# Differential attention stage: V stored entirely as high/low pairs, score PSUM tiles widened to two banks with one evacuation per pair, and the output-projection scratch pools laid out again

A Trainium2 kernel in Tile, reviewed for correctness before it was run.

## The reference

~~~python
import math
import jax, jax.numpy as jnp
from jax import lax
import numpy as np
D_MODEL = 1024
BATCH = 1
SEQ = 2048
DEPTH = 1
CTX_LEN = 256
GRID_W = 64
EPS = 1e-6
MIX_WIDTH = D_MODEL
GLA_WIDTH = MIX_WIDTH // 2
DIFF_WIDTH = MIX_WIDTH - GLA_WIDTH
GLA_HEADS = 4
GLA_DV = GLA_WIDTH // GLA_HEADS
GLA_DK = GLA_DV // 2
GLA_QK = GLA_HEADS * GLA_DK
GLA_GATE_RANK = 16
GLA_GATE_NORM = 16.0
GLA_CHUNK = 64
DIFF_HEADS = 4
DIFF_DV = DIFF_WIDTH // DIFF_HEADS
DIFF_DH = DIFF_DV // 2
ROPE_BASE = 10000.0
ROPE_AXIS_DIM = DIFF_DH // 2
Q_BLOCK = 128
FFN_HIDDEN = ((8 * D_MODEL // 3 + 255) // 256) * 256
IN_SIZES = (GLA_QK, GLA_QK, GLA_WIDTH, GLA_WIDTH, 2 * GLA_GATE_RANK, DIFF_WIDTH, DIFF_WIDTH, DIFF_WIDTH)
W_IN_COLS = sum(IN_SIZES)
kernel_name = "hymba_gla_diffattn_dit_block"
def rmsnorm(x, g):
    xf = x.astype(jnp.float32)
    y = xf * lax.rsqrt(jnp.mean(xf * xf, axis=-1, keepdims=True) + EPS)
    return (y * g.astype(jnp.float32)).astype(x.dtype)
def modulate(x, g, shift, scale):
    return rmsnorm(x, g) * (1 + scale) + shift
def split_heads(t, n_heads):
    b, n, _ = t.shape
    return t.reshape(b, n, n_heads, -1).transpose(0, 2, 1, 3)
def merge_heads(t):
    b, h, n, d = t.shape
    return t.transpose(0, 2, 1, 3).reshape(b, n, h * d)
def adaln_params(cond, w_mod, b_mod):
    return jnp.split(jax.nn.silu(cond) @ w_mod + b_mod, 6, axis=-1)
def axial_rope_tables(n_tokens):
    rows = n_tokens // GRID_W
    t = jnp.arange(rows * GRID_W)
    row = (t // GRID_W).astype(jnp.float32)
    col = (t % GRID_W).astype(jnp.float32)
    n_freq = ROPE_AXIS_DIM // 2
    inv_freq = ROPE_BASE ** (-jnp.arange(n_freq, dtype=jnp.float32) / n_freq)
    ang = jnp.stack([row[:, None] * inv_freq, col[:, None] * inv_freq], axis=1)
    return jnp.cos(ang), jnp.sin(ang)
def apply_axial_rope(x, cos, sin):
    xr = x.reshape(x.shape[:-1] + (2, 2, ROPE_AXIS_DIM // 2))
    x1, x2 = xr[..., 0, :], xr[..., 1, :]
    cs = cos[:, None].astype(x.dtype)
    sn = sin[:, None].astype(x.dtype)
    out = jnp.stack([x1 * cs - x2 * sn, x2 * cs + x1 * sn], axis=-2)
    return out.reshape(x.shape)
def project(h, w_in):
    points = np.cumsum(IN_SIZES)[:-1].tolist()
    return jnp.split(h @ w_in, points, axis=-1)
def gla_inputs(parts, gate_up, gate_bias):
    gq, gk, gv, gr, gdown = parts[:5]
    q = split_heads(gq, GLA_HEADS) * (GLA_DK ** -0.5)
    k = split_heads(gk, GLA_HEADS)
    v = split_heads(gv, GLA_HEADS)
    down = gdown.astype(jnp.float32).reshape(gdown.shape[:-1] + (2, GLA_GATE_RANK))
    logits = jnp.einsum('bnzr,zrk->bnzk', down, gate_up.astype(jnp.float32)) + gate_bias.astype(jnp.float32)
    log_alpha = jax.nn.log_sigmoid(logits) / GLA_GATE_NORM
    g_f = split_heads(log_alpha[:, :, 0], GLA_HEADS)
    g_b = split_heads(log_alpha[:, :, 1], GLA_HEADS)
    return q, k, v, gr, g_f, g_b
def gla_chunk_scan(q, k, v, g, s0):
    b, h, n, dk = q.shape
    dv = v.shape[-1]
    nc = n // GLA_CHUNK
    def chunks(t):
        return jnp.moveaxis(t.astype(jnp.float32).reshape(b, h, nc, GLA_CHUNK, t.shape[-1]), 2, 0)
    mask = jnp.tril(jnp.ones((GLA_CHUNK, GLA_CHUNK), dtype=bool))
    def step(state, inp):
        qc, kc, vc, gc = inp
        cum = jnp.cumsum(gc, axis=2)
        o_inter = jnp.einsum('bhcd,bhde->bhce', qc * jnp.exp(cum), state)
        rel = cum[:, :, :, None, :] - cum[:, :, None, :, :]
        decay = jnp.exp(jnp.where(mask[:, :, None], rel, -jnp.inf))
        attn = jnp.einsum('bhid,bhjd,bhijd->bhij', qc, kc, decay)
        o = o_inter + jnp.einsum('bhij,bhje->bhie', attn, vc)
        last = cum[:, :, -1:, :]
        state = jnp.exp(last[:, :, 0, :, None]) * state + jnp.einsum('bhcd,bhce->bhde', kc * jnp.exp(last - cum), vc)
        return state, o
    s_final, o = lax.scan(step, s0, (chunks(q), chunks(k), chunks(v), chunks(g)))
    o = jnp.moveaxis(o, 0, 2).reshape(b, h, n, dv)
    return s_final, o.astype(v.dtype)
def gla_bidir(q, k, v, g_f, g_b, s0_f, s0_b):
    flip = lambda t: jnp.flip(t, axis=2)
    s_f, o_f = gla_chunk_scan(q, k, v, g_f, s0_f)
    s_b, o_b = gla_chunk_scan(flip(q), flip(k), flip(v), flip(g_b), s0_b)
    return s_f, s_b, o_f + flip(o_b)
def gla_merge(o, r, norm_g):
    return merge_heads(rmsnorm(o, norm_g)) * jax.nn.silu(r)
def diff_qkv(parts, q_norm_g, k_norm_g):
    dq, dk, dv = parts[5:]
    b, n, _ = dq.shape
    q = rmsnorm(dq.reshape(b, n, DIFF_HEADS, 2, DIFF_DH).transpose(0, 2, 1, 3, 4), q_norm_g)
    k = rmsnorm(dk.reshape(b, n, DIFF_HEADS, 2, DIFF_DH).transpose(0, 2, 1, 3, 4), k_norm_g)
    v = split_heads(dv, DIFF_HEADS)
    return q, k, v
def diff_attend(q, k_all, v_all, lam):
    b, h, n = q.shape[:3]
    nb = n // Q_BLOCK
    q_blocks = jnp.moveaxis(q.reshape(b, h, nb, Q_BLOCK, 2, DIFF_DH), 2, 0)
    def one_block(qb):
        s = jnp.einsum('bhqcd,bhkcd->bhcqk', qb, k_all).astype(jnp.float32) * (DIFF_DH ** -0.5)
        p = jax.nn.softmax(s, axis=-1)
        a = (p[:, :, 0] - lam.astype(jnp.float32) * p[:, :, 1]).astype(v_all.dtype)
        return jnp.einsum('bhqk,bhkd->bhqd', a, v_all)
    o = lax.map(one_block, q_blocks)
    return jnp.moveaxis(o, 0, 2).reshape(b, h, n, DIFF_DV)
def diff_merge(o, norm_g, lam_init):
    return merge_heads(rmsnorm(o, norm_g) * (1.0 - lam_init))
def swiglu(h, w_in, w_out):
    gate, up = jnp.split(h @ w_in, 2, axis=-1)
    return (jax.nn.silu(gate) * up) @ w_out
def setup_inputs(seed: int = 0) -> dict:
    key = jax.random.key(seed)
    ks = jax.random.split(key, 20)
    f32 = jnp.float32
    nrm = lambda k, shape, s: jax.random.normal(k, shape, f32) * s
    return {
        "x": nrm(ks[0], (BATCH, SEQ, D_MODEL), 1.0),
        "c": nrm(ks[1], (BATCH, D_MODEL), 1.0),
        "ctx": nrm(ks[2], (BATCH, CTX_LEN, D_MODEL), 1.0),
        "c_ctx": nrm(ks[3], (D_MODEL,), 1.0),
        "w_mod": nrm(ks[4], (DEPTH, D_MODEL, 6 * D_MODEL), 0.5 * D_MODEL ** -0.5),
        "b_mod": nrm(ks[5], (DEPTH, 6 * D_MODEL), 0.01),
        "norm1_g": 1.0 + nrm(ks[6], (DEPTH, D_MODEL), 0.02),
        "w_in": nrm(ks[7], (DEPTH, D_MODEL, W_IN_COLS), D_MODEL ** -0.5),
        "gla_gate_up": nrm(ks[8], (DEPTH, 2, GLA_GATE_RANK, GLA_QK), GLA_GATE_RANK ** -0.5),
        "gla_gate_bias": nrm(ks[9], (DEPTH, 2, GLA_QK), 0.1),
        "gla_norm_g": 1.0 + nrm(ks[10], (DEPTH, GLA_DV), 0.02),
        "diff_q_norm_g": 1.0 + nrm(ks[11], (DEPTH, DIFF_DH), 0.02),
        "diff_k_norm_g": 1.0 + nrm(ks[12], (DEPTH, DIFF_DH), 0.02),
        "diff_lambda_q": nrm(ks[13], (DEPTH, 2, DIFF_DH), 0.1),
        "diff_lambda_k": nrm(ks[14], (DEPTH, 2, DIFF_DH), 0.1),
        "diff_norm_g": 1.0 + nrm(ks[15], (DEPTH, DIFF_DV), 0.02),
        "w_out": nrm(ks[16], (DEPTH, MIX_WIDTH, D_MODEL), MIX_WIDTH ** -0.5),
        "norm2_g": 1.0 + nrm(ks[17], (DEPTH, D_MODEL), 0.02),
        "w_ffn_in": nrm(ks[18], (DEPTH, D_MODEL, 2 * FFN_HIDDEN), D_MODEL ** -0.5),
        "w_ffn_out": nrm(ks[19], (DEPTH, FFN_HIDDEN, D_MODEL), FFN_HIDDEN ** -0.5),
    }
def reference(x, c, ctx, c_ctx, w_mod, b_mod, norm1_g, w_in, gla_gate_up, gla_gate_bias, gla_norm_g,
              diff_q_norm_g, diff_k_norm_g, diff_lambda_q, diff_lambda_k, diff_norm_g, w_out, norm2_g,
              w_ffn_in, w_ffn_out):
    b = x.shape[0]
    cos, sin = axial_rope_tables(x.shape[1])
    zero_state = jnp.zeros((b, GLA_HEADS, GLA_DK, GLA_DV), jnp.float32)
    for l in range(DEPTH):
        lam_init = 0.8 - 0.6 * math.exp(-0.3 * l)
        lam = (jnp.exp(jnp.sum(diff_lambda_q[l, 0] * diff_lambda_k[l, 0]))
               - jnp.exp(jnp.sum(diff_lambda_q[l, 1] * diff_lambda_k[l, 1])) + lam_init)
        sh1, sc1, gt1, sh2, sc2, gt2 = [m[:, None, :] for m in adaln_params(c, w_mod[l], b_mod[l])]
        csh1, csc1, cgt1, csh2, csc2, cgt2 = adaln_params(c_ctx, w_mod[l], b_mod[l])
        pc = project(modulate(ctx, norm1_g[l], csh1, csc1), w_in[l])
        qg_c, kg_c, vg_c, r_c, gf_c, gb_c = gla_inputs(pc, gla_gate_up[l], gla_gate_bias[l])
        s_f, s_b, og_c = gla_bidir(qg_c, kg_c, vg_c, gf_c, gb_c, zero_state, zero_state)
        qd_c, kd_c, vd_c = diff_qkv(pc, diff_q_norm_g[l], diff_k_norm_g[l])
        px = project(modulate(x, norm1_g[l], sh1, sc1), w_in[l])
        qg, kg, vg, r, gf, gb = gla_inputs(px, gla_gate_up[l], gla_gate_bias[l])
        _, _, og = gla_bidir(qg, kg, vg, gf, gb, s_f, s_b)
        qd, kd, vd = diff_qkv(px, diff_q_norm_g[l], diff_k_norm_g[l])
        qd = apply_axial_rope(qd, cos, sin)
        kd = apply_axial_rope(kd, cos, sin)
        od = diff_attend(qd, jnp.concatenate([kd_c, kd], axis=2), jnp.concatenate([vd_c, vd], axis=2), lam)
        mix = jnp.concatenate([gla_merge(og, r, gla_norm_g[l]), diff_merge(od, diff_norm_g[l], lam_init)], axis=-1) @ w_out[l]
        x = x + gt1 * mix
        x = x + gt2 * swiglu(modulate(x, norm2_g[l], sh2, sc2), w_ffn_in[l], w_ffn_out[l])
        if l < DEPTH - 1:
            od_c = diff_attend(qd_c, kd_c, vd_c, lam)
            mix_c = jnp.concatenate([gla_merge(og_c, r_c, gla_norm_g[l]), diff_merge(od_c, diff_norm_g[l], lam_init)], axis=-1) @ w_out[l]
            ctx = ctx + cgt1 * mix_c
            ctx = ctx + cgt2 * swiglu(modulate(ctx, norm2_g[l], csh2, csc2), w_ffn_in[l], w_ffn_out[l])
    return x
_drawn_inputs = setup_inputs
def setup_inputs(seed=0):
    import zlib
    import numpy as np
    out = dict(_drawn_inputs(seed))
    spreads = {}
    factors = {'ctx': 4.672,
     'b_mod': 4.206,
     'norm1_g': 8.0,
     'gla_gate_bias': 8.0,
     'gla_norm_g': 8.0,
     'diff_q_norm_g': 8.0,
     'diff_k_norm_g': 8.0,
     'diff_lambda_q': 8.0,
     'diff_lambda_k': 8.0,
     'diff_norm_g': 8.0,
     'norm2_g': 8.0}
    for name, (base, spread) in spreads.items():
        noise = np.random.default_rng([zlib.crc32(name.encode()), seed]).standard_normal(out[name].shape)
        drawn = base * np.exp(spread * noise) if base else spread * noise
        out[name] = __import__('jax').numpy.asarray(drawn.astype(out[name].dtype))
    for name, factor in factors.items():
        out[name] = (out[name] * factor).astype(out[name].dtype)
    return out
~~~

## The kernel before

This version passed the check below.

Parts that the change does not touch are left out, as marked.

~~~python
import math
from contextlib import ExitStack
import numpy as np
import concourse.bass as bass
import concourse.tile as tile
from concourse import mybir
from concourse.masks import make_identity
from concourse._compat import with_exitstack
F32 = mybir.dt.float32
F32R = mybir.dt.float32r
AF = mybir.ActivationFunctionType
ALU = mybir.AluOpType
AX = mybir.AxisListType
PSUM = bass.MemoryType.PSUM
DRAM = bass.MemoryType.DRAM
P = 128
D = 1024
KT = 8
SEQ = 2048
CTX = 256
NK = SEQ + CTX
NG = NK // 256
NT = SEQ // P
HID = 2816
NH = HID // P
EPS = 1e-6
LAM_INIT = 0.8 - 0.6 * math.exp(-0.3 * 0)
GCOLS = 1568
NS, NTB, NO = 4, 3, 1
GA, GB, EQB, DEFER = 2, 5, 2, 4
ORD0, ORD1 = (4, 5, 6, 7, 3, 2, 1, 0), (0, 1, 2, 3, 4, 5, 6, 7)
AHEAD, EARLY = 3, 6
PREP, MOD = (0, 7, 13), (1, 8, 10, 12, 14)
BKP, BX, TLAG, MT = (7, 15, 23, 31), 42, 18, (2, 10, 18, 24, 44)
FIRST, LAST = (4,), (4,)
CD, LAG, LOOK = 4, 12, 2
MS = {mybir.EngineType.PE}
BKL = (3, 6, 9, 12)
PB, VFP = 6, (0, 3)
CSPLIT = ((2, 0, 1152), (2, 1152, 2304))
WPOOL = (0,)
VF = tuple(t for t in range(NK // P) if t % 6 in VFP)
VH = tuple(t for t in range(NK // P) if t not in VF)
LEVELS = (1, 2, 4, 8, 16, 32, 64)
@with_exitstack
def dit_block(ctx: ExitStack, tc: tile.TileContext, x, c, cx, c_ctx, w_mod, b_mod, norm1_g, w_in, gate_up,
# ... lines 47 to 49 left out
    V, S, T, G = nc.vector, nc.scalar, nc.tensor, nc.gpsimd
    ST, LR, SR = nc.sync, nc.sync, nc.sync
# ... lines 52 to 57 left out
    const = ctx.enter_context(tc.tile_pool(name="const", bufs=1))
    dram = ctx.enter_context(tc.tile_pool(name="dram", bufs=1, space=DRAM))
    def dtile(name, shape, dt=F32):
        return dram.tile(list(shape), dt, name=name, tag=name)
    def ctile(name, shape, dt=F32):
        return const.tile(list(shape), dt, name=name, tag=name)
    def f(ap):
        return ap.bitcast(F32)
    def mul(o, a, b, eng=None):
        (eng or V).tensor_tensor(out=o, in0=a, in1=b, op=ALU.mult)
    def add(o, a, b, eng=None):
        (eng or V).tensor_tensor(out=o, in0=a, in1=b, op=ALU.add)
    def sub(o, a, b, eng=None):
        return (eng or V).tensor_tensor(out=o, in0=a, in1=b, op=ALU.subtract)
    def split(hi, lo, src):
        return S.activation(hi, src, AF.Copy), sub(lo, src, f(hi))
# ... lines 74 to 90 left out
    Tall = ctile("Tall", [P, NT + 2, 4])
    sb_d = dtile("sb", [64, 512])
    dgain = ctile("dgain", [P, 1])
    gbias = cols[:, 49:53]
# ... lines 95 to 101 left out
    glagain = ctile("glagain", [P, P])
    gt_d = [dtile("gt1", [P, D]), dtile("gt2", [P, D])]
    hd = [(dtile(f"hdh{g}", [P, KT, 256], F32R), dtile(f"hdl{g}", [P, KT, 256], F32R)) for g in range(NG)]
    rs_d = [dtile(f"rs{t}", [P, 512]) for t in range(NT)]
    qi_d = [dtile(f"qi{t}", [P, 512]) for t in range(NT)]
    oi_d = [dtile(f"oi{t}", [P, 512]) for t in range(NT)]
    su_d = [(dtile(f"sf{t}", [64, 512]), dtile(f"ub{t}", [64, 512])) for t in range(NT)]
    q_d = [dtile(f"q{u}", [P, 4, SEQ], F32R) for u in "hl"]
    k_d = [dtile(f"k{u}", [P, 4, NK], F32R) for u in "hl"]
    v_d = {"f": dtile("vf", [P, len(VF), 512]), "h": dtile("vh", [P, len(VH), 512], F32R),
           "l": dtile("vl", [P, len(VH), 512], F32R)}
    md_d = [[dtile(f"md{h}_{t}", [P, P]) for t in range(NT)] for h in range(4)]
    x1_d = [dtile(f"x1_{t}", [P, D]) for t in range(NT)]
    h2_d = [[dtile(f"h2_{k}{b}", [P, 4, 512]) for b in range(2)] for k in range(2)]
    act_d = [[dtile(f"act{h}{b}", [P, 4, NH, P]) for b in range(2)] for h in range(2)]
    def rms_rstd(pool, ss, n, width, nm):
        sd = pool.tile([P, width], F32, name=nm + "_sd", tag=nm + "_sd")
        S.activation(sd, ss, AF.Sqrt, bias=eps_t, scale=1.0 / n)
        rs = pool.tile([P, width], F32, name=nm + "_rs", tag=nm + "_rs")
        V.reciprocal(rs, sd)
        return rs
    def modulated(xin, pool, psp, Ac, Bc, dest, done=None, hb=2):
        xn = []
        for t in range(2):
            n_t = pool.tile([P, D], F32, name="xn", tag="xn")
            ss = pool.tile([P, 1], F32, name="ss", tag="ss")
            S.activation(n_t, xin[t], AF.Square, accum_out=ss)
            rs = rms_rstd(pool, ss, D, 1, "n")
            V.tensor_scalar(out=n_t, in0=xin[t], scalar1=rs, scalar2=None, op0=ALU.mult)
            xn.append(n_t)
        yield
        for kp in range(KT // 2):
            ps = psp.tile([P, 2, 256], F32, name="tp", tag="tp")
            ht = pool.tile([P, 2, 256], F32, name="ht", tag="ht", bufs=hb)
            hi, lo = dest(kp)
            for j in range(2):
                k = 2 * kp + j
                for t in range(2):
                    T.transpose(ps[:, j, t * P:(t + 1) * P], xn[t][:, k * P:(k + 1) * P], ident)
            for j in range(2):
                k = 2 * kp + j
                V.tensor_scalar(out=ht[:, j, :], in0=ps[:, j, :], scalar1=Ac[:, k:k + 1], scalar2=Bc[:, k:k + 1],
                                op0=ALU.mult, op1=ALU.add)
            split(hi, lo, ht)
            if done is not None:
                done(kp, hi, lo)
            yield
    with ExitStack() as st:
        wsa = st.enter_context(tc.tile_pool(name="s12a", bufs=1, reuse_waits="tile"))
        hsh = st.enter_context(tc.tile_pool(name="s12h", bufs=2, reuse_waits="tile"))
        wsb = st.enter_context(tc.tile_pool(name="s12b", bufs=1, reuse_waits="tile"))
        st1 = st.enter_context(ExitStack())
        wp = st1.enter_context(tc.tile_pool(name="s1w", bufs=1, reuse_waits="tile"))
        wk = st1.enter_context(tc.tile_pool(name="s1k", bufs=2, reuse_waits="tile"))
        raw = st1.enter_context(tc.tile_pool(name="s1r", bufs=2, reuse_waits="tile"))
        ps_mm = st1.enter_context(tc.tile_pool(name="s1mm", bufs=4, space=PSUM, reuse_waits="tile"))
        ps_tp = st1.enter_context(tc.tile_pool(name="s1tp", bufs=2, space=PSUM, reuse_waits="tile"))
        ps_t4 = st1.enter_context(tc.tile_pool(name="s1t4", bufs=2, space=PSUM, reuse_waits="tile"))
        crow = wp.tile([16, P], F32, name="crow")
        load(crow[0:8, :], c.rearrange("o (k p) -> (o k) p", p=P))
        load(crow[8:16, :], c_ctx.rearrange("(k p) -> k p", p=P))
        rows = wp.tile([69, P], F32, name="rows")
        xin0 = []
        for t in range(2):
            xt = wk.tile([P, D], F32, name="xt", tag="xt")
# ... lines 167 to 169 left out
        psr = ps_tp.tile([P, 2, 256], F32, name="tp", tag="tp")
        T.transpose(psr[:, 0, 0:16], crow, ident[0:16, 0:16])
        V.tensor_copy(cols[:, 0:16], psr[:, 0, 0:16])
        cch = wp.tile([P, KT, 2], F32R, name="cch")
        ccl = wp.tile([P, KT, 2], F32R, name="ccl")
        split(cch, ccl, cc)
        pmod = [ps_mm.tile([P, 512], F32, name="mm", tag="mm") for _ in range(4)]
        for k in range(KT):
# ... lines 178 to 185 left out
            if k % 4 < 2:
                wm = raw.tile([P, 2 * D], F32, name="wr", tag="wr")
            else:
                tag_ = ("hh", "hl")[k % 2]
                wm = hsh.tile([P, 2 * D], F32, name=tag_, tag=tag_)
# ... lines 191 to 193 left out
            wmh = pool_.tile([P, 2 * D], F32R, name=f"wh{u}", tag=f"wh{u}")
            wml = pool_.tile([P, 2 * D], F32R, name=f"wl{u}", tag=f"wl{u}")
# ... lines 196 to 200 left out
        psr = ps_tp.tile([P, 2, 256], F32, name="tp", tag="tp")
# ... lines 202 to 204 left out
        psc = ps_tp.tile([P, 2, 256], F32, name="tp", tag="tp")
        pscv = psc[:, 0, 0:32].rearrange("p (u k s) -> p u s k", u=2, s=2)
        for j in range(4):
            modr = wk.tile([2, 512], F32, name="w", tag="w", bufs=3)
# ... lines 209 to 215 left out
        def load_w(tag, o0, n, rows_=False):
            wsh = wsa if tag == 1 else wsb
            wh = wsh.tile([P, KT, n], F32R, name=f"wh{tag}", tag=f"wh{tag}")
            wl = wsh.tile([P, KT, n], F32R, name=f"wl{tag}", tag=f"wl{tag}")
            if rows_:
                for k in range(0, KT, 4):
                    w = raw.tile([P, 4, 512], F32, name="wr", tag="wr")
# ... lines 223 to 226 left out
            for a in range(0, n, 256):
                m = min(256, n - a)
                w = raw.tile([P, KT, 256], F32, name="wr", tag="wr")
# ... lines 230 to 238 left out
        lq = wk.tile([P, P], F32, name="gc", tag="gc")
        lk = wk.tile([P, P], F32, name="gc", tag="gc")
# ... lines 241 to 243 left out
        le = wp.tile([P, 2], F32, name="le")
# ... lines 245 to 247 left out
        gq = wp.tile([P, 64], F32, name="gq")
        gk = wp.tile([P, 64], F32, name="gk")
# ... lines 250 to 256 left out
        def mod_tail(step):
            i, k0 = divmod(step * 4, KT)
            if k0 == 0:
                tail_acc[i] = wk.tile([P, D], F32, name="macc", tag="macc", bufs=1)
            acc = tail_acc[i]
            for k in range(k0, k0 + 4):
                wm = raw.tile([P, D], F32, name="wm", tag="wm")
# ... lines 264 to 271 left out
            if i in (0, 3):
                dst = wk.tile([P, D], F32, name="xt", tag="xt")
                load(dst, b_mod[0:1, (2 + i) * D:(3 + i) * D].broadcast_to([P, D]))
                for j in range(2):
                    ps = ps_mm.tile([P, 512], F32, name="mm", tag="mm")
# ... lines 277 to 279 left out
            else:
                ps = ps_mm.tile([P, 512], F32, name="mm", tag="mm")
# ... lines 282 to 289 left out
        def build(g):
            s = 1 if g == 0 else 0
            xin = list(xin0) if g == NG - 1 else []
            for t in range(2 - len(xin)):
                xt = wk.tile([P, D], F32, name="xt", tag="xt")
                load(xt, cx[0, t * P:(t + 1) * P, :] if g == 0 else x[0, ((g - 1) * 2 + t) * P:((g - 1) * 2 + t + 1) * P, :])
                xin.append(xt)
            def dest(kp):
                if kp == 0:
                    tiles[g] = [hsh.tile([P, KT, 256], F32R, name=n, tag=n) for n in ("hh", "hl")]
# ... lines 300 to 311 left out
        def proj(g, t, i):
# ... lines 313 to 316 left out
            if g > 0 and tt not in rcs:
                rcs[tt] = wk.tile([P, 2, 64], F32, name="rc", tag="rc", bufs=3)
# ... lines 319 to 321 left out
            ps = ps_mm.tile([P, 512], F32, name="mm", tag="mm")
# ... lines 323 to 326 left out
            if i == 2:
                if tt in VF:
                    vf = wk.tile([P, 512], F32, name="u", tag="u")
                    S.activation(vf, ps, AF.Copy)
                    store(v_d["f"][:, VF.index(tt), :], vf)
                else:
                    vh = wk.tile([P, 512], F32R, name="th", tag="th")
                    vl = wk.tile([P, 512], F32R, name="tl", tag="tl")
# ... lines 335 to 339 left out
            u = wk.tile([P, 8, 64], F32, name="u", tag="u")
            w = wk.tile([P, 8, 64], F32, name="w", tag="w", bufs=3)
            uf, wf = (a.rearrange("p e d -> p (e d)") for a in (u, w))
            S.activation(uf, ps, AF.Square)
            ss = wk.tile([P, 8], F32, name="ss", tag="ss")
# ... lines 345 to 351 left out
            else:
                gc = wk.tile([P, 2, 64], F32, name="gc", tag="gc")
# ... lines 354 to 360 left out
                r2 = wk.tile([P, 8, 64], F32, name="r2", tag="r2", bufs=1)
# ... lines 362 to 370 left out
        def head_t(i, lt, tt, wf):
            def go():
                pt = ps_t4.tile([P, 4, P], F32, name="t4", tag="t4")
                for h in range(4):
                    T.transpose(pt[:, h, :], wf[:, h * P:(h + 1) * P], ident)
                th = wk.tile([P, 4, P], F32R, name="th", tag="th")
                tl = wk.tile([P, 4, P], F32R, name="tl", tag="tl")
# ... lines 378 to 416 left out
        wk = st.enter_context(tc.tile_pool(name="s2k", bufs=2, reuse_waits="tile"))
        gl = st.enter_context(tc.tile_pool(name="s2g", bufs=2, reuse_waits="tile"))
        gz = st.enter_context(tc.tile_pool(name="s2z", bufs=1, reuse_waits="tile"))
        ps_mm = st.enter_context(tc.tile_pool(name="s2mm", bufs=3, space=PSUM, reuse_waits="tile"))
        ps_z = st.enter_context(tc.tile_pool(name="s2zz", bufs=1, space=PSUM, reuse_waits="tile"))
        ps_lv = st.enter_context(tc.tile_pool(name="s2lv", bufs=2, space=PSUM, reuse_waits="tile"))
        ps_gm = st.enter_context(tc.tile_pool(name="s2gm", bufs=2, space=PSUM, reuse_waits="tile"))
        U8 = mybir.dt.uint8
        msk = gz.tile([P, 7, P], U8, name="msk")
        mskf = wk.tile([P, 7 * P], F32, name="eq", tag="eq", bufs=EQB)
# ... lines 427 to 429 left out
        for b in LEVELS:
            z = gz.tile([P, 4, P], F32, name=f"kz{b}")
# ... lines 432 to 434 left out
        WG = [(0, 512), (512, 512), (1024, 272), (1296, 272)]
        wg = [wg0, wg1] + [tuple(w[:, :, a:a + 272] for w in wg23) for a in (0, 272)]
        hts = {}
        def load_h(g):
            if g < 2:
                hts[g] = tiles[g]
            elif g < NG:
                hh = hsh.tile([P, KT, 256], F32R, name="hh", tag="hh")
                hl = hsh.tile([P, KT, 256], F32R, name="hl", tag="hl")
# ... lines 444 to 446 left out
        def gate(dn, al):
            dT = wk.tile([32, P], F32, name="dT", tag="dT")
            pt = ps_z.tile([P, 4, P], F32, name="z", tag="z")
# ... lines 450 to 452 left out
            zm = wk.tile([P, 4, P], F32, name="zm", tag="zm", bufs=1)
            pz = ps_z.tile([P, 4, P], F32, name="z", tag="z")
# ... lines 455 to 465 left out
        def gproj(tt, cols_=(3, 0, 1, 2)):
# ... lines 467 to 471 left out
            for i in cols_:
# ... lines 473 to 476 left out
                ps = ps_mm.tile([P, 512], F32, name="mm", tag="mm")
# ... lines 478 to 484 left out
                if i == 0:
                    e0 = a0 // 64
                    eq = wk.tile([P, 8, 2, 64], F32, name="eq", tag="eq", bufs=EQB)
                    S.activation(eq[:, e0:8], ps[:, 0:n - a0].rearrange("p (e d) -> p e d", d=64).unsqueeze(2)
                                 .broadcast_to([P, 8 - e0, 2, 64]), AF.Copy)
                elif i == 1:
                    ev = wk.tile([P, 512], F32, name="ev", tag="ev", bufs=4)
                    S.activation(ev, ps, AF.Copy)
                    tok[tt] = (eq, ev, al)
                else:
                    rn = 272 if i == 2 else 240
                    if i == 3:
                        dn = wk.tile([P, 32], F32, name="dn", tag="dn")
                        S.activation(dn, ps[:, 240:272], AF.Copy)
                        al = wk.tile([P, 4, P], F32, name="al", tag="al", bufs=3)
                        gt_ = gate(dn, al)
                    if g > 0:
                        rt = wk.tile([P, 272], F32, name="rt", tag="rt")
# ... lines 503 to 506 left out
        def gla_chunk(tt):
# ... lines 508 to 510 left out
            if lat:
                pq = ps_gm.tile([P, 4, P], F32, name="gm", tag="gm")
                for h in range(4):
                    T.transpose(pq[:, h, :], qk[:, h].rearrange("p r d -> p (r d)"), ident)
                qq = gl.tile([P, 4, P], F32, name="qq", tag="qq")
                V.scalar_tensor_tensor(out=qq, in0=pq, scalar=0.125, in1=Tl, op0=ALU.mult, op1=ALU.mult)
                sd = gl.tile([P, 4, 64], F32, name="sd", tag="sd", bufs=1)
                V.scalar_tensor_tensor(out=sd, in0=qk[:, 0:4, 0, :], scalar=0.25, in1=qk[:, 4:8, 0, :], op0=ALU.mult, op1=ALU.mult)
                s4 = gl.tile([P, 4], F32, name="s4", tag="s4")
                V.tensor_reduce(out=s4, in_=sd, axis=AX.X, op=ALU.add)
                at = gl.tile([P, 4, P], F32, name="at", tag="at")
                G.memset(at, 0.0)
            pk = ps_gm.tile([P, 4, P], F32, name="gm", tag="gm")
            for h in range(4):
                T.transpose(pk[:, h, :], qk[:, 4 + h].rearrange("p r d -> p (r d)"), ident)
            kk = gl.tile([P, 4, P], F32, name="kk", tag="kk")
# ... lines 527 to 531 left out
            for li, b in enumerate(LEVELS):
# ... lines 533 to 536 left out
                if lat:
# ... lines 538 to 542 left out
                    pl = ps_lv.tile([P, 4, P], F32, name="lv", tag="lv")
# ... lines 544 to 552 left out
                if b < 64:
                    Tn = gl.tile([P, 4, P // (2 * b)], F32, name=f"T{2 * b}", tag=f"T{2 * b}", bufs=2)
# ... lines 555 to 559 left out
            pn = ps_gm.tile([P, 4, P], F32, name="gm", tag="gm")
            for h in range(4):
                T.transpose(pn[:, h, :], kk[:, h, :], ident)
            kn = gl.tile([P, 4, P], F32, name="kn", tag="kn", bufs=1)
            S.activation(kn, pn, AF.Copy)
            if lat:
                yield
                po = ps_gm.tile([P, 4, P], F32, name="gm", tag="gm")
                for h in range(4):
                    T.matmul(po[:, h, :], at[:, h, :], vv[:, h * P:(h + 1) * P], start=True, stop=True)
                oi = gl.tile([P, 4, P], F32, name="oi", tag="oi", bufs=1)
# ... lines 571 to 575 left out
            pu = ps_gm.tile([P, 4, P], F32, name="gm", tag="gm")
            for h in range(4):
                T.matmul(pu[:, h, :], kn[:, h, :], vv[:, h * P:(h + 1) * P], start=True, stop=True)
            if tt == 0:
                S0 = gl.tile([P, 4, P], F32, name="S", tag="S")
                V.tensor_copy(S0, pu)
                state["S"] = S0
            elif tt == 1:
                S1 = gl.tile([P, 4, P], F32, name="S", tag="S")
# ... lines 585 to 588 left out
                Ub = gl.tile([P, 4, P], F32, name="Ub", tag="Ub", bufs=1)
                Sb = gl.tile([P, 4, P], F32, name="oi", tag="oi", bufs=1)
# ... lines 591 to 596 left out
            else:
                S0 = state["S"]
                S1 = gl.tile([P, 4, P], F32, name="S", tag="S")
                store(su_d[lt][0], S0[lo].rearrange("p h d -> p (h d)"))
                for h in range(4):
                    V.scalar_tensor_tensor(out=S1[lo, h, :], in0=S0[lo, h, :], scalar=Tall[lo, tt, h:h + 1],
                                           in1=pu[lo, h, :], op0=ALU.mult, op1=ALU.add)
                Ub = gl.tile([P, 4, P], F32, name="Ub", tag="Ub", bufs=1)
                S.activation(Ub[hi], pu[hi], AF.Copy)
# ... lines 606 to 610 left out
        with tc.manual_schedule(engines={mybir.EngineType.PE}):
            first, second, late = None, None, []
            for slot in range(2 * NG + 2):
# ... lines 614 to 626 left out
                if first is not None and second is not None:
                    seq.pop()
                step, acc_, cnt = total / max(1, len(seq)), 0, 0
                seq = iter(seq)
                for u in units:
# ... lines 632 to 646 left out
    with ExitStack() as st:
        sm = st.enter_context(tc.tile_pool(name="s3m", bufs=6, reuse_waits="tile"))
        pa = st.enter_context(tc.tile_pool(name="s3pa", bufs=4, reuse_waits="tile"))
        kv = st.enter_context(tc.tile_pool(name="s3kv", bufs=1, reuse_waits="tile"))
        ap = st.enter_context(tc.tile_pool(name="s3a", bufs=3, reuse_waits="tile"))
        sp = st.enter_context(tc.tile_pool(name="s3s", bufs=2, reuse_waits="tile"))
        qp = st.enter_context(tc.tile_pool(name="s3q", bufs=2, reuse_waits="tile"))
        kp_ = st.enter_context(tc.tile_pool(name="s3k", bufs=3, reuse_waits="tile"))
        pb = st.enter_context(tc.tile_pool(name="s3pb", bufs=PB, reuse_waits="tile"))
        ps_s = st.enter_context(tc.tile_pool(name="s3ps", bufs=NS, space=PSUM, reuse_waits="tile"))
        ps_t = st.enter_context(tc.tile_pool(name="s3pt", bufs=NTB, space=PSUM, reuse_waits="tile"))
        ps_o = st.enter_context(tc.tile_pool(name="s3po", bufs=NO, space=PSUM, reuse_waits="tile"))
        NKT = NK // P
        CH = [(0, 512), (512, 512), (1024, 512), (1536, 512), (2048, 256)]
# ... lines 661 to 669 left out
        def load_k(h, c_):
            k1 = kp_.tile([P, NK], F32R, name="k1", tag="k1")
            for u in range(2):
                loadr(k1[u * 64:(u + 1) * 64, :], k_d[u][c_ * 64:(c_ + 1) * 64, h, :])
            ks_[h, c_] = k1
        def load_v(h, n):
            nf, nh = len(VFP), 6 - len(VFP)
            hs = slice(h * P, (h + 1) * P)
            v = []
            for u, m, dt, ld in (("f", nf, F32, load), ("h", nh, F32R, loadr), ("l", nh, F32R, loadr)):
                if m:
                    v.append(kv.tile([P, m, P], dt, name=f"v{u}{n}", tag=f"v{u}{n}"))
                    ld(v[-1], v_d[u][:, n * m:(n + 1) * m, hs])
                else:
                    v.append(None)
            for j in range(6):
                if j in VFP:
                    vs_[h, n * 6 + j] = (v[0][:, VFP.index(j), :],)
                else:
                    e = j - sum(w < j for w in VFP)
                    vs_[h, n * 6 + j] = (v[1][:, e, :], v[2][:, e, :])
        def load_q(h, qb, half):
            qd = [[qp.tile([P, 256], F32R, name=f"q{u}{c_}", tag=f"q{u}{c_}") for c_ in range(2)] for u in "hl"]
            o0 = qb * 512 + half * 256
            for u in range(2):
                for c_ in range(2):
                    for r_ in range(2):
                        loadr(qd[u][c_][r_ * 64:(r_ + 1) * 64, :], q_d[u][c_ * 64:(c_ + 1) * 64, h, o0:o0 + 256])
            qs_[h, qb, half] = qd
        def score_stream():
            later, ring = [], iter(range(64))
            for bi, (h, qb, i0, nq) in enumerate(blocks):
                as_[bi] = []
                for i in range(i0, i0 + nq):
                    qd = qs_[h, qb, i // 2]
                    qc = slice(i % 2 * P, (i % 2 + 1) * P)
                    pr = [(pa if next(ring) % (4 + PB) < 4 else pb).tile([P, NK], F32, name="p0", tag="p0"), sp.tile([P, NK], F32, name="p1", tag="p1")]
                    as_[bi].append(pr[0])
                    ls = []
                    for c_ in range(2):
                        mx = sm.tile([P, 5], F32, name="mx", tag="mx")
                        for j, (o0, n) in enumerate(CH):
                            ps = ps_s.tile([P, 512], F32, name="s", tag="s")
                            T.matmul(ps[:, 0:n], qd[0][c_][:, qc], ks_[h, c_][:, o0:o0 + n], start=True, stop=False)
                            T.matmul(ps[:, 0:n], qd[1][c_][:, qc], ks_[h, c_][:, o0:o0 + n], start=False, stop=True)
                            V.tensor_scalar(out=pr[c_][:, o0:o0 + n], in0=ps[:, 0:n], scalar1=1.0, scalar2=-3.0e38,
                                            op0=ALU.mult, op1=ALU.max, accum_out=mx[:, j:j + 1])
                            if j == len(CH) - 1:
                                nm = sm.tile([P, 1], F32, name="nm", tag="nm")
                                V.tensor_reduce(out=nm, in_=mx, axis=AX.X, op=ALU.max, negate=True)
                                l = l0all[:, qb * 4 + i, h:h + 1] if c_ == 0 else sm.tile([P, 1], F32, name="l1", tag="l1")
                                S.activation(pr[c_], pr[c_], AF.Exp, bias=nm, accum_out=l)
                                ls.append(l)
                                if c_ == 1:
                                    later.append([CD, combine(pr, ls, bi == len(blocks) - 1 and i >= i0 + nq - 2)])
                            for e in list(later):
                                e[0] -= 1
# ... lines 727 to 732 left out
        def combine(pr, ls, last):
            def go():
                r1 = sm.tile([P, 1], F32, name="r1", tag="r1")
                V.reciprocal(r1, ls[1])
                cf = sm.tile([P, 1], F32, name="cf", tag="cf")
                V.tensor_scalar(out=cf, in0=ls[0], scalar1=r1, scalar2=neglam, op0=ALU.mult, op1=ALU.mult)
                for e, o0, o1 in CSPLIT:
                    p0, p1 = pr[0][:, o0:o1], pr[1][:, o0:o1]
                    if e == 0 or last:
                        V.scalar_tensor_tensor(out=p0, in0=p1, scalar=cf, in1=p0, op0=ALU.mult, op1=ALU.add)
                    else:
                        V.tensor_scalar(out=p1, in0=p1, scalar1=cf, scalar2=None, op0=ALU.mult)
                        add(p0, p1, p0, G)
            return go
        def av_stream():
            ats, po, ending = {}, None, []
            NB = len(blocks) * NKT
            for p in range(NB + LOOK + 4):
                if p < NB:
                    bi, kt = divmod(p, NKT)
                    nq = blocks[bi][3]
                    pt = ps_t.tile([P, 4, P], F32, name="t", tag="t")
                    for i in range(nq):
                        T.transpose(pt[:, i, :], as_[bi][i][:, kt * P:(kt + 1) * P], ident)
                    if kt % 6 in VFP:
                        at = ap.tile([P, 4, P], F32, name="at", tag="at", bufs=LOOK + 2)
                        S.activation(at[:, 0:nq, :], pt[:, 0:nq, :], AF.Copy)
                        ats[p] = (at,)
                    else:
                        ah = ap.tile([P, 4, P], F32R, name="ah", tag="at", bufs=LOOK + 2)
                        al = ap.tile([P, 4, P], F32R, name="al", tag="al", bufs=LOOK + 2)
# ... lines 764 to 771 left out
                if 0 <= a < NB:
                    bi, kt = divmod(a, NKT)
                    h, qb, i0, nq = blocks[bi]
                    if kt == 0:
                        po = ps_o.tile([P, 4, P], F32, name="o", tag="o")
# ... lines 777 to 781 left out
                    if kt == NKT - 1:
                        ot = ap.tile([P, 4, P], F32, name="ot", tag="ot", bufs=1)
# ... lines 784 to 790 left out
        def av_end(h, t0, nq, ot):
            def go():
                pn = ps_t.tile([P, 4, P], F32, name="t", tag="t")
                for i in range(nq):
                    T.transpose(pn[:, i, :], ot[:, i, :], ident)
                on = ap.tile([P, 4, P], F32, name="on", tag="on", bufs=1)
# ... lines 797 to 826 left out
    with ExitStack() as st:
        h2p = st.enter_context(tc.tile_pool(name="s45h", bufs=1, reuse_waits="tile"))
        pad = st.enter_context(tc.tile_pool(name="s45pad", bufs=1, side="right"))
        G.memset(pad.tile([P, 56], F32, name="pad"), 0.0)
        sl0 = st.enter_context(tc.tile_pool(name="s45o", bufs=1, reuse_waits="tile"))
        rsk = st.enter_context(ExitStack())
        st6 = st.enter_context(ExitStack())
        def h2_blocks():
            return [[h2p.tile([P, 4, 512], F32, name=f"hb{k}{b}", tag=f"hb{k}{b}") for b in range(2)] for k in range(2)]
        def slot(pool, i):
            return [first.pop((i, u)) if (i, u) in first else
                    pool.tile([P, 4, 512], F32R, name=f"o{i}{u}", tag=f"o{i}{u}") for u in "hl"]
        hb, first = h2_blocks(), {}
        slots = {i: slot(sl0, i) for i in range(2)}
        st1 = st.enter_context(ExitStack())
        xlp = rsk.enter_context(tc.tile_pool(name="s4xl", bufs=1, side="right", reuse_waits="tile"))
        gp = st1.enter_context(tc.tile_pool(name="s4gt", bufs=1, reuse_waits="tile"))
        htp = st1.enter_context(tc.tile_pool(name="s4ht", bufs=2, reuse_waits="tile"))
        wp = st1.enter_context(tc.tile_pool(name="s4w", bufs=1, reuse_waits="tile"))
        ph = st1.enter_context(tc.tile_pool(name="s4h", bufs=2, reuse_waits="tile"))
        ps_gm = st1.enter_context(tc.tile_pool(name="s4gm", bufs=1, space=PSUM, reuse_waits="tile"))
        ps_tp = st1.enter_context(tc.tile_pool(name="s4tp", bufs=3, space=PSUM, reuse_waits="tile"))
        ps_mm = st1.enter_context(tc.tile_pool(name="s4mm", bufs=4, space=PSUM, reuse_waits="tile"))
        st1e = st1.enter_context(ExitStack())
        xp = st1e.enter_context(tc.tile_pool(name="s4x", bufs=4, side="right", reuse_waits="tile"))
        xnp = st1e.enter_context(tc.tile_pool(name="s4n", bufs=2, side="right", reuse_waits="tile"))
        pp = st1e.enter_context(tc.tile_pool(name="s4p", bufs=2, reuse_waits="tile"))
        wk = st1e.enter_context(tc.tile_pool(name="s4k", bufs=2, reuse_waits="tile"))
        gl = st1e.enter_context(tc.tile_pool(name="s4g", bufs=2, reuse_waits="tile"))
        gt1 = gp.tile([P, D], F32, name="gt1")
        load(gt1, gt_d[0])
        state = {}
        wo = {k: tuple(wp.tile([P, D], F32R, name=f"wo{u}_{k}") for u in "hl") for k in ORD1}
        for n, k in enumerate(ORD0):
            pool, tag = {3: (xnp, "xn"), 2: (xnp, "xn"), 1: (ph, "mh"), 0: (ph, "ml")}.get(k, (xp, "xt"))
            w = pool.tile([P, D], F32, name="wr", tag=tag)
# ... lines 863 to 865 left out
        def gla_out(lt, mixt):
            lo, hi = slice(0, 64), slice(64, 128)
            St = gl.tile([P, 4, P], F32, name="S", tag="S")
# ... lines 869 to 871 left out
            else:
                Ub = gl.tile([P, 4, P], F32, name="Ub", tag="Ub")
                load(Ub[hi].rearrange("p h d -> p (h d)"), su_d[lt + 1][1])
                for h in range(4):
                    V.scalar_tensor_tensor(out=St[hi, h, :], in0=state["St"][hi, h, :], scalar=Tall[hi, lt + 3, h:h + 1],
                                           in1=Ub[hi, h, :], op0=ALU.mult, op1=ALU.add)
            state["St"] = St
            qi = gl.tile([P, 4, P], F32, name="qq", tag="qq", bufs=1)
            load(qi.rearrange("p h t -> p (h t)"), qi_d[lt])
            oi = gl.tile([P, 4, P], F32, name="kk", tag="kk", bufs=1)
            load(oi.rearrange("p h d -> p (h d)"), oi_d[lt])
            rt = gl.tile([P, 512], F32, name="vv", tag="vv", bufs=1)
            load(rt, rs_d[lt])
            po = ps_gm.tile([P, 4, P], F32, name="gm", tag="gm")
# ... lines 886 to 890 left out
            ss = gl.tile([P, 4], F32, name="gss", tag="gss")
# ... lines 892 to 898 left out
        def prep(lt):
            mx = pp.tile([P, D], F32, name="mx", tag="mx")
            for h in range(4):
                load(mx[:, 512 + h * P:512 + (h + 1) * P], md_d[h][lt])
            xt = (xp if lt else xlp).tile([P, D], F32, name="xt", tag="xt")
            load(xt, x[0, lt * P:(lt + 1) * P, :])
            gla_out(lt, mx[:, 0:512])
            mh = ph.tile([P, KT, P], F32R, name="mh", tag="mh")
            ml = ph.tile([P, KT, P], F32R, name="ml", tag="ml")
            ss = pp.tile([P, 4], F32, name="ss4", tag="ss4")
            l2 = pp.tile([P, 4], F32, name="l2", tag="l2")
            for h in range(4):
                S.activation(mh[:, h, :], mx[:, 512 + h * P:512 + (h + 1) * P], AF.Square, accum_out=ss[:, h:h + 1])
            V.scalar_tensor_tensor(out=l2, in0=l0all[:, lt, :], scalar=P * EPS, in1=l0all[:, lt, :],
                                   op0=ALU.mult, op1=ALU.mult)
            add(ss, ss, l2)
            sd = pp.tile([P, 4], F32, name="sd4", tag="sd4")
            S.activation(sd, ss, AF.Sqrt, scale=1.0 / P)
            rs = pp.tile([P, 4], F32, name="rs4", tag="rs4")
# ... lines 918 to 922 left out
            for u in (1, 0):
                yield
                pt = ps_tp.tile([P, 4, P], F32, name="tp", tag="tp")
# ... lines 926 to 934 left out
        def main(lt):
            mh, ml, xt = ready.pop(lt)
            x1 = x1s[lt] = xt
            for j, order in enumerate((ORD0, ORD1)):
                ps = ps_mm.tile([P, 512], F32, name="mm", tag="mm")
# ... lines 940 to 948 left out
        def mod2(g):
            b, o0 = (g % 4) // 2, (g % 2) * 256
            xn = []
            for t in range(2):
                n_t = xnp.tile([P, D], F32, name="xn", tag="xn")
                ss = wk.tile([P, 1], F32, name="ss", tag="ss")
# ... lines 955 to 959 left out
            for kp in range(KT // 2):
                ps = ps_tp.tile([P, 2, 256], F32, name="tp", tag="tp")
# ... lines 962 to 964 left out
                else:
                    ht = htp.tile([P, 2, 256], F32, name="ht", tag="ht")
# ... lines 967 to 985 left out
        SEQ_P = ((0, True), (1, True), (0, False), (2, True), (3, True), (2, False), (3, False))
# ... lines 987 to 997 left out
        def last_group():
            xt = h2p.tile([P, 2, D], F32, name="lx", tag="hb00")
            xn = h2p.tile([P, 2, D], F32, name="lxn", tag="hb01")
            ht = h2p.tile([P, KT, 256], F32, name="lht", tag="hb10")
            ss = tmp.tile([P, 2], F32, name="lss", tag="lss")
# ... lines 1003 to 1010 left out
            for kp in range(KT // 2):
                ps = ps5.tile([P, 2, 256], F32, name="p1", tag="p1")
# ... lines 1013 to 1025 left out
        def fetch(n):
            j = work[n][1]
            w = rwp[n % 2].tile([P, KT, 2, P], F32, name="wi", tag="wi")
# ... lines 1029 to 1031 left out
        def weights(n, i):
# ... lines 1033 to 1039 left out
            if i == 1:
                s2 = tmp.tile([P, 4, P], F32, name="s2", tag="s2")
                s3 = tmp.tile([P, 4, P], F32, name="s3", tag="s3")
# ... lines 1043 to 1050 left out
            if n == NH - 1 and i == 6:
                w = rwp[NH % 2].tile([P, KT, 2, P], F32R, name="wi", tag="wi")
                kept[n, i] = w[:, 0:2].rearrange("p a b n -> p (a b) n"), w[:, 2:4].rearrange("p a b n -> p (a b) n")
            else:
                kept[n, i] = [opp.tile([P, 4, P], F32R, name=f"w{u}", tag=f"w{u}") for u in "hl"]
            split(*kept[n, i], sums[n][i])
        banks, e = [None] * 4, {}
        def product(n, i):
            bk, new = SEQ_P[i]
            if new:
                banks[bk] = ps5.tile([P, 512], F32, name=f"p{bk}", tag=f"p{bk}")
# ... lines 1062 to 1073 left out
        def etile(nm, bufs):
            e[nm] = ep.tile([P, 512], F32, name=nm, tag=nm, bufs=bufs)
# ... lines 1076 to 1097 left out
        HC = NH // 2
        downs, chunks = {}, {}
        def tokens(lt, c_, ar, pair):
            load(ar, act_d[lt // 8][lt // 4 % 2][:, lt % 4, c_ * HC:(c_ + 1) * HC])
            split(*pair, ar)
            chunks[lt, c_] = pair
        def first_pair(t):
            return [h2p.tile([P, HC, P], F32R, name=f"c{t}{u}", tag=f"hb{t}{u}") for u in range(2)]
        waiting = []
        def down_weights(dd, js):
            b, m = js[0] // len(js) % 2, len(js)
            w = sl0.tile([P, m, 512], F32, name="wo", tag=f"o{b}h")
            load(w, w_fo[0, js[0] * P:(js[0] + m) * P, dd * 512:(dd + 1) * 512].rearrange("(j p) n -> p j n", p=P))
            if dd == 0 and js[0] == 0 or dd == 1 and js[0] in (2, 4):
                for z in range(0, m, 2):
                    v = (z if dd == 0 else js[0] - 2) // 2
                    wt = sl0.tile([P, 2, 2, 512], F32R, name="wot", tag=f"o{v}l")
# ... lines 1115 to 1119 left out
        def place_weights():
            for dd, j, w in waiting:
                wt = wop.tile([P, 2, 512], F32R, name="wot", tag="wot")
# ... lines 1123 to 1126 left out
        with tc.manual_schedule(engines=MS):
# ... lines 1128 to 1142 left out
            opp = st6.enter_context(tc.tile_pool(name="s5w", bufs=6, side="right", reuse_waits="tile"))
            rwp = [st6.enter_context(tc.tile_pool(name=f"s5r{u}", bufs=1, side="right", reuse_waits="tile")) for u in range(2)]
            tmp = st6.enter_context(tc.tile_pool(name="s5t", bufs=1, side="right", reuse_waits="tile"))
# ... lines 1146 to 1150 left out
        sl1 = st6.enter_context(tc.tile_pool(name="s5o", bufs=1, reuse_waits="tile"))
        ep = st6.enter_context(tc.tile_pool(name="s5e", bufs=1, side="right", reuse_waits="tile"))
        ps5 = st6.enter_context(tc.tile_pool(name="s5ps", bufs=2, space=PSUM, reuse_waits="tile"))
        first[6, "h"] = sl1.tile([P, 4, 512], F32R, name="o6h", tag="o6h")
        flat = [(n, i) for n in range(len(work)) for i in range(7)]
        with tc.manual_schedule(engines=MS):
# ... lines 1157 to 1161 left out
            for m, (n, i) in enumerate(flat):
# ... lines 1163 to 1181 left out
                if n == len(work) - 3 and i == 0:
                    tokens(8, 0, h2p.tile([P, HC, P], F32, name="ar", tag="hb10"), first_pair(0))
                if n == len(work) - 1:
                    if i in (1, 2):
                        down_weights(0, range(4 * i - 4, 4 * i))
                    if i == 4:
                        ar = rwp[0].tile([P, KT * 2 * P], F32, name="ar", tag="wi")
# ... lines 1189 to 1191 left out
        gtp = st.enter_context(tc.tile_pool(name="s6g", bufs=1, reuse_waits="tile"))
        acp = st.enter_context(tc.tile_pool(name="s6a", bufs=4, reuse_waits="tile"))
        wop = st.enter_context(tc.tile_pool(name="s6w", bufs=NH - 2, reuse_waits="tile"))
        arp = st.enter_context(tc.tile_pool(name="s6ar", bufs=2, reuse_waits="tile"))
        ps6 = st.enter_context(tc.tile_pool(name="s6ps", bufs=4, space=PSUM, reuse_waits="tile"))
        def next_tokens(lt, c_):
            tokens(lt, c_, arp.tile([P, HC, P], F32, name="ar", tag="ar"),
                   [acp.tile([P, HC, P], F32R, name=f"a{u}", tag=f"a{u}") for u in "hl"])
        pairs = [(dd, lt) for dd in range(2) for lt in (*range(8, 16, 2), *range(0, 8, 2))]
        with tc.manual_schedule(engines=MS):
            for n, (dd, lt) in enumerate(pairs):
                js = slice(dd * 512, (dd + 1) * 512)
                ps = [ps6.tile([P, 512], F32, name="o", tag="o") for _ in range(2)]
                x1t = []
                for c_ in range(2):
# ... lines 1207 to 1212 left out
                    if n == 0 and c_ == 0:
# ... lines 1214 to 1216 left out
                        gt2 = gtp.tile([P, D], F32, name="gt2")
                        load(gt2, gt_d[1])
                    if c_ == 1:
                        for t in range(2):
                            x1t.append(h2p.tile([P, 512], F32, name="x1t", tag=f"hb{t}0"))
# ... lines 1222 to 1232 left out
                for t in range(2):
                    o = h2p.tile([P, 512], F32, name="ot", tag=f"hb{t}1")
# ... lines 1235 to 1237 left out
_INS = ["x", "c", "ctx", "c_ctx", "w_mod", "b_mod", "norm1_g", "w_in", "gla_gate_up", "gla_gate_bias", "gla_norm_g",
# ... lines 1239 to 1252 left out
def kernel(**inputs):
# ... lines 1254 to 1257 left out
    for name in _INS:
        a = np.ascontiguousarray(inputs[name])
        arrays[f"in_{name}"] = a
        args.append(nc.dram_tensor(f"in_{name}", a.shape, mybir.dt.from_np(a.dtype), kind="ExternalInput").ap())
    for name, a in _constants().items():
        arrays[f"const_{name}"] = a
        args.append(nc.dram_tensor(f"const_{name}", a.shape, mybir.dt.from_np(a.dtype), kind="ExternalInput").ap())
    res = nc.dram_tensor("res", (1, SEQ, D), F32, kind="ExternalOutput").ap()
# ... lines 1266 to 1270 left out
~~~

## The change

The change evacuates attention scores in spans of 1024 columns. Two 512-column matmul groups share a two-bank PSUM tile, and one VectorE instruction copies both and takes their row maximum, so each score row needs three evacuations instead of five. All V tiles now use the float32r high/low split, so the AV product takes the same path for every key tile. In the next stage the `s4h` pool moves below the weight pool, and the last two raw `w_out` blocks borrow the `mx` slots. The split output weights then stay clear of attention buffers that live to the end of that stage.

~~~diff
--- before.py
+++ after.py
@@ -35,9 +35,9 @@
 FIRST, LAST = (4,), (4,)
 CD, LAG, LOOK = 4, 12, 2
 MS = {mybir.EngineType.PE}
 BKL = (3, 6, 9, 12)
-PB, VFP = 6, (0, 3)
+PB, VFP = 6, ()
 CSPLIT = ((2, 0, 1152), (2, 1152, 2304))
 WPOOL = (0,)
 VF = tuple(t for t in range(NK // P) if t % 6 in VFP)
 VH = tuple(t for t in range(NK // P) if t not in VF)
@@ -107,9 +107,9 @@
     oi_d = [dtile(f"oi{t}", [P, 512]) for t in range(NT)]
     su_d = [(dtile(f"sf{t}", [64, 512]), dtile(f"ub{t}", [64, 512])) for t in range(NT)]
     q_d = [dtile(f"q{u}", [P, 4, SEQ], F32R) for u in "hl"]
     k_d = [dtile(f"k{u}", [P, 4, NK], F32R) for u in "hl"]
-    v_d = {"f": dtile("vf", [P, len(VF), 512]), "h": dtile("vh", [P, len(VH), 512], F32R),
+    v_d = {"h": dtile("vh", [P, len(VH), 512], F32R),
            "l": dtile("vl", [P, len(VH), 512], F32R)}
     md_d = [[dtile(f"md{h}_{t}", [P, P]) for t in range(NT)] for h in range(4)]
     x1_d = [dtile(f"x1_{t}", [P, D]) for t in range(NT)]
     h2_d = [[dtile(f"h2_{k}{b}", [P, 4, 512]) for b in range(2)] for k in range(2)]
@@ -652,9 +652,9 @@
         sp = st.enter_context(tc.tile_pool(name="s3s", bufs=2, reuse_waits="tile"))
         qp = st.enter_context(tc.tile_pool(name="s3q", bufs=2, reuse_waits="tile"))
         kp_ = st.enter_context(tc.tile_pool(name="s3k", bufs=3, reuse_waits="tile"))
         pb = st.enter_context(tc.tile_pool(name="s3pb", bufs=PB, reuse_waits="tile"))
-        ps_s = st.enter_context(tc.tile_pool(name="s3ps", bufs=NS, space=PSUM, reuse_waits="tile"))
+        ps_s = st.enter_context(tc.tile_pool(name="s3ps", bufs=NS // 2, space=PSUM, reuse_waits="tile"))
         ps_t = st.enter_context(tc.tile_pool(name="s3pt", bufs=NTB, space=PSUM, reuse_waits="tile"))
         ps_o = st.enter_context(tc.tile_pool(name="s3po", bufs=NO, space=PSUM, reuse_waits="tile"))
         NKT = NK // P
         CH = [(0, 512), (512, 512), (1024, 512), (1536, 512), (2048, 256)]
@@ -706,15 +706,20 @@
                     pr = [(pa if next(ring) % (4 + PB) < 4 else pb).tile([P, NK], F32, name="p0", tag="p0"), sp.tile([P, NK], F32, name="p1", tag="p1")]
                     as_[bi].append(pr[0])
                     ls = []
                     for c_ in range(2):
-                        mx = sm.tile([P, 5], F32, name="mx", tag="mx")
+                        mx = sm.tile([P, 3], F32, name="mx", tag="mx")
                         for j, (o0, n) in enumerate(CH):
-                            ps = ps_s.tile([P, 512], F32, name="s", tag="s")
+                            if j % 2 == 0:
+                                ps2 = ps_s.tile([P, 2, 512], F32, name="s", tag="s")
+                            ps = ps2[:, j % 2]
                             T.matmul(ps[:, 0:n], qd[0][c_][:, qc], ks_[h, c_][:, o0:o0 + n], start=True, stop=False)
                             T.matmul(ps[:, 0:n], qd[1][c_][:, qc], ks_[h, c_][:, o0:o0 + n], start=False, stop=True)
-                            V.tensor_scalar(out=pr[c_][:, o0:o0 + n], in0=ps[:, 0:n], scalar1=1.0, scalar2=-3.0e38,
-                                            op0=ALU.mult, op1=ALU.max, accum_out=mx[:, j:j + 1])
+                            if j % 2 or j == len(CH) - 1:
+                                a0 = j // 2 * 1024
+                                V.tensor_scalar(out=pr[c_][:, a0:o0 + n], in0=ps2.rearrange("p b n -> p (b n)")[:, 0:o0 + n - a0],
+                                                scalar1=1.0, scalar2=-3.0e38, op0=ALU.mult, op1=ALU.max,
+                                                accum_out=mx[:, j // 2:j // 2 + 1])
                             if j == len(CH) - 1:
                                 nm = sm.tile([P, 1], F32, name="nm", tag="nm")
                                 V.tensor_reduce(out=nm, in_=mx, axis=AX.X, op=ALU.max, negate=True)
                                 l = l0all[:, qb * 4 + i, h:h + 1] if c_ == 0 else sm.tile([P, 1], F32, name="l1", tag="l1")
@@ -840,11 +845,11 @@
         slots = {i: slot(sl0, i) for i in range(2)}
         st1 = st.enter_context(ExitStack())
         xlp = rsk.enter_context(tc.tile_pool(name="s4xl", bufs=1, side="right", reuse_waits="tile"))
         gp = st1.enter_context(tc.tile_pool(name="s4gt", bufs=1, reuse_waits="tile"))
+        ph = st1.enter_context(tc.tile_pool(name="s4h", bufs=2, reuse_waits="tile"))
         htp = st1.enter_context(tc.tile_pool(name="s4ht", bufs=2, reuse_waits="tile"))
         wp = st1.enter_context(tc.tile_pool(name="s4w", bufs=1, reuse_waits="tile"))
-        ph = st1.enter_context(tc.tile_pool(name="s4h", bufs=2, reuse_waits="tile"))
         ps_gm = st1.enter_context(tc.tile_pool(name="s4gm", bufs=1, space=PSUM, reuse_waits="tile"))
         ps_tp = st1.enter_context(tc.tile_pool(name="s4tp", bufs=3, space=PSUM, reuse_waits="tile"))
         ps_mm = st1.enter_context(tc.tile_pool(name="s4mm", bufs=4, space=PSUM, reuse_waits="tile"))
         st1e = st1.enter_context(ExitStack())
@@ -857,9 +862,9 @@
         load(gt1, gt_d[0])
         state = {}
         wo = {k: tuple(wp.tile([P, D], F32R, name=f"wo{u}_{k}") for u in "hl") for k in ORD1}
         for n, k in enumerate(ORD0):
-            pool, tag = {3: (xnp, "xn"), 2: (xnp, "xn"), 1: (ph, "mh"), 0: (ph, "ml")}.get(k, (xp, "xt"))
+            pool, tag = {3: (xnp, "xn"), 2: (xnp, "xn"), 1: (pp, "mx"), 0: (pp, "mx")}.get(k, (xp, "xt"))
             w = pool.tile([P, D], F32, name="wr", tag=tag)
             load(w, w_out[0, k * P:(k + 1) * P, :])
             with tc.high_priority(offset=tc.cur_priority - marks[3 + 2 * n]):
                 split(*wo[k], w)
~~~

## The check

The check is the build for the chip, then a run in the instruction-level simulator with its race detector on. The run must end, and the outputs must be finite and agree with the reference within bounds. The ways it can end:

A. it passes
B. a data race: two accesses to the same memory (SBUF, PSUM or DRAM) that nothing orders, a PSUM bank conflict among them
C. a semaphore race: a wait that different increments can meet, or an increment or clear that is not ordered with a wait and can change what the wait sees
D. deadlock or hang: instructions wait on each other for ever, whether the build finds the cycle, the simulator stops, or the run times out
E. NaN or inf turns up in an output or on the way
F. wrong values: finite, but they differ from the reference by more than the check allows
G. a read of memory that was never written or still holds another tile's data, or an access out of bounds
H. the build refuses the kernel: no space, an operand or instruction that the hardware rules do not allow, or a check of the builder such as low-precision accumulation
I. the chip stops the program with an error

## The review, before the run

**PSUM space and banks.** `ps_s` now has `NS // 2` = 2 slots of `[P, 2, 512]` F32, which is 4 KiB or two banks each, so 4 banks. With `NTB` = 3 and `NO` = 1 the total is 8, as before. Each matmul writes `ps[:, 0:n]` with `ps = ps2[:, j % 2]`, so it stays inside one bank. Each bank gets its own `start=True`, so no start clears another open group's bits. One VectorE read then spans two banks. The Trainium skill's advanced-details page says trn2 can read several PSUM banks with one instruction, so this should build. It is the first multi-bank tile in the visible code.

**Indices, j by j.**
- j=1: `a0` = 0, input 0:1024, output 0:1024, `mx` column 0.
- j=3: `a0` = 1024, input 0:1024, output 1024:2048, column 1.
- j=4: fresh tile, `a0` = 2048, input 0:256, output 2048:2304, column 2.

All of `mx[P, 3]` is written before `tensor_reduce`. The unwritten second bank of the j=4 tile is never read. The partial index and the tile-level `rearrange` both follow patterns already used (`qk[:, 4 + h]`, `qi.rearrange`).

**Slot progress.** PE is in manual order, so a stalled evacuation could block it. Suppose VectorE waits for a `p0` slot. PE can issue j=0,1 in one slot and j=2,3 in the other, then stops at j=4. With four single banks it also stopped at j=4, so the run-ahead is the same. The first write to `p0` merely moves from j=0 to j=1. `p1` needs the combine from two rows earlier. The `later` countdown still runs per j and is untouched, so the order against the AV transposes is unchanged.

**V layout.** `VFP = ()` gives `VF` empty and `VH` = all 18 tiles. `v_d["f"]` is gone. Its two users are guarded, by `if tt in VF` and by `if m:` with m = 0. In `load_v`, nh = 6 and e = j, so the slices `n*6:(n+1)*6` cover 18. In stage 1 every V tile now takes `th`/`tl`, which are released by the stores. `al` is now allocated on every key tile with `LOOK + 2` = 4 slots, the same depth `at` already sustained.

**AV start flag.** Key tile 0 was always the plain F32 path and is now the split path. The matmul lines are not shown. They must set start only on the first product of kt 0. `load_v` handles either half being empty, which suggests the parameter was meant to be swept. This place deserves the least trust.

**SBUF.** `kv` grows from 15360 to 18432 bytes per partition. The stage 3 pools shown come to about 186 KB. The stage 4 pools shown come to about 207 KB, and their sizes are unchanged. So stage 3 is not the limit.

**Stage 4 layout.** From the stage base, `ap` ends near 76.7 KB. `wp` now starts at 90112, so no `wo` tile touches `ap`. `ph` does overlap `ap`, but it no longer holds raw weights, and `mh`/`ml` are first needed by `prep`. `pp` is created before the loop that borrows it.

**The `mx` tag.** Order of use is `wr` k=1, `wr` k=0, then the `prep` tiles, in two slots. Each `wr` is freed by its own split, which depends only on its load and on the `wo` memory from stage 3. Neither depends on `prep`, so there is no cycle. The borrowed slots lie over `pb`. Its last users are rows 54–59; rows 60–63 are in `pa`. They are therefore free before the last block's AV work ends.

**Ordering.** Every new overlap is between tiles tracked by the framework, and no raw semaphores are added. Pool exit order stays nested: `pp` in `st1e`, `ph` in `st1`.

**Numerics.** Twelve of 18 key tiles already used the split product and passed. Extending it to the other six should not move the error materially. The row maximum covers the same columns.

Chances: A 86%, B 2%, C 1%, D 3%, E 1%, F 2%, G 1%, H 4%, I 0%.

Forecast: A

## The result

The version passed the check. It also gave the right result on a Trainium2 chip.

## Which parts matter

Each of these was run through the same check:

- the change without its part at lines 656 to 656 (from `ps_s = st.enter_context(tc.tile_pool(name="s3ps", bufs=NS, space=PSUM,`) of the kernel before: was refused by the build ("ValueError: Not enough space for pool "s3pt" with 6 kb per partition, max_allocated=0 in MemoryType.PSUM. There was 0 banks left /   Pool allocated at kernel.py:657 /   line 1272, in kernel: dit_block(tc, *args, res)")
- the change without its part at lines 710 to 716 (from `mx = sm.tile([P, 5], F32, name="mx", tag="mx")`) of the kernel before: passed the check
- the change without its part at lines 844 to 846 (from `htp = st1.enter_context(tc.tile_pool(name="s4ht", bufs=2, reuse_waits=`) of the kernel before: passed the check

## Why

**PSUM count.** A score tile is now `[P, 2, 512]` F32, which is 4 KiB per partition or two banks. `bufs=NS // 2` gives two slots, so the scores take 4 banks. `NTB` = 3 and `NO` = 1 bring the total to 8.

Of the three parts left out in turn, this is the one whose absence failed the check. With `bufs=NS` kept, four two-bank slots use all 8 banks. The build then refused the next pool: "Not enough space for pool "s3pt" with 6 kb per partition", with "0 banks left". The halved slot count is therefore needed by the wider tile.

**One bank per matmul.** `ps = ps2[:, j % 2]` selects one 512-column half, and both matmuls of a group write `ps[:, 0:n]` with n at most 512. The Trainium skill's PSUM page limits a matmul output to one bank and says a starting matmul clears the written-bits of that bank. Each half is a bank of its own with its own `start=True`, so no group clears another's bits. A single 1024-column matmul would have broken that rule (not run).

**Evacuation.** The condition `if j % 2 or j == len(CH) - 1` fires at j = 1, 3 and 4. With `a0 = j // 2 * 1024` the outputs are columns 0:1024, 1024:2048 and 2048:2304, which cover all 2304 once. The input slice ends at `o0 + n - a0`, so the last trip reads 256 columns and leaves the unwritten second bank alone. Reading the whole tile there would have touched bytes that no matmul of that trip wrote (not run).

**Row maximum.** `accum_out=mx[:, j // 2:j // 2 + 1]` fills columns 0, 1 and 2 of the `[P, 3]` tile before `tensor_reduce` reads it. Had `mx` stayed `[P, 5]`, two columns would have been read unwritten (not run).

**Progress.** Tile dependencies make the VectorE read wait for both halves, and a slot is reused only after that read. Two slots of two banks let PE run through j = 0 to 3, as four single banks did. With the wide evacuation taken out and the halved pool kept, only two single-bank slots remained, and that version passed. So correctness did not depend on four banks of run-ahead.

**V.** With `VFP = ()`, `VF` is empty and `VH` holds all 18 tiles. The removed `v_d["f"]` is reached, in the code shown, only under `if tt in VF` in `proj` and under `if m:` in `load_v`, where m is 0. Without that second guard the key `"f"` would be missing when the kernel is built (not run).

**Stage 4.** Leaving `ph` after `wp` also passed, so the new pool order is not needed for correctness. The borrowed `mx` slots hold at this point: `pp` is created before the weight loop. The two `wr` tiles fill its two `mx` slots first, and `split(*wo[k], w)` releases each without needing `prep`.

**What is not settled.** No run took out the V change or the borrowed `mx` tag alone. The start flags of the AV matmuls stand in lines left out; the passing result covers them, the shown code does not. The run times of the versions are not shown, so any gain in speed is open.

## On a chip

This version also gave the right result on a Trainium2 chip, so the VectorE read across two PSUM banks worked there, which agrees with the Trainium skill's advanced-details page. A simulator pass alone would have left that support, and real timing between TensorE writes and VectorE reads, to be shown. Nothing shown tells how many chip runs were made.

## The review in hindsight

The forecast was right. The deciding steps were the bank count, "so 4 banks. With `NTB` = 3 and `NO` = 1 the total is 8", and the index table for j = 1, 3 and 4. The refused build confirms the two-banks-per-slot count behind the first.

The slot argument, "so the run-ahead is the same", is sound for the stall it supposes, before the first evacuation into a score tile; once the half-used j = 4 tile holds a slot, two wide slots can give less run-ahead than four single banks. The run with two single-bank slots shows more room than it claimed, because half that run-ahead also passed.

The stage 4 paragraph works out that `wp` starts at 90112, past the end of `ap`. The run with the old pool order passed, so the overlap it avoids is a question of waiting, not of correctness. The review does not say so plainly, though its "Every new overlap is between tiles tracked by the framework" gives the reason.

The place given least trust, the start flag of key tile 0, lay in lines left out, and marking it as doubtful was fair. The SBUF totals of about 186 KB and 207 KB are stated without their terms, so a reader must redo the sums to check them.

## What to carry to other kernels

When a PSUM tile grows to several banks, count banks as slots times banks per slot over every open pool; keeping the old slot count here was refused by the build. Then work out each partial trip: which bank was written, which slice is read, and whether each accumulator column is filled before its reduction. Separate changes that correctness needs from those that only move buffers: here the halved slot count was needed by the wider tile, and the new pool order was not.
